# A change to a kernel

A Trainium2 kernel in Tile. Each change is traced through the code before it is run; then its result is given, and at the end why.

## The inputs

From the reference program:

~~~python
D_MODEL = 1024
BATCH = 1
SEQ = 2048
DEPTH = 1
HEAD_DIM = 64
N_Q_HEADS = 8
N_KV_HEADS = 2
Q_PER_KV = N_Q_HEADS // N_KV_HEADS
ATTN_WIDTH = N_Q_HEADS * HEAD_DIM
KV_WIDTH = N_KV_HEADS * HEAD_DIM
WINDOW = 128
ATTN_BLOCK = 128
ROPE_THETA = 10000.0
SSM_HEADS = 8
SSM_HEAD_DIM = 64
SSM_WIDTH = SSM_HEADS * SSM_HEAD_DIM
SSM_GROUPS = 2
HEADS_PER_GROUP = SSM_HEADS // SSM_GROUPS
D_STATE = 128
CONV_WIDTH = 4
CHUNK = 128
CONV_CH = SSM_WIDTH + 2 * SSM_GROUPS * D_STATE
MIX_WIDTH = ATTN_WIDTH + SSM_WIDTH
IN_PROJ = ATTN_WIDTH + 2 * KV_WIDTH + SSM_WIDTH + CONV_CH + SSM_HEADS
D_FF = -(-8 * D_MODEL // (3 * 256)) * 256
N_MOD = 6
EPS = 1e-6
kernel_name = "hymba_swa_sink_ssd_adaln_layer"
~~~

The reference program's inputs, by name, type and shape:

~~~text
x: float32 [1, 2048, 1024]
c: float32 [1, 1024]
positions: int32 [1, 2048]
w_ada: float32 [1, 1024, 6144]
b_ada: float32 [1, 6144]
norm1_w: float32 [1, 1024]
w_in: float32 [1, 1024, 2312]
conv_w: float32 [1, 4, 1024]
conv_b: float32 [1, 1024]
dt_bias: float32 [1, 8]
a_log: float32 [1, 8]
d_skip: float32 [1, 8]
attn_sinks: float32 [1, 8]
ssm_norm_w: float32 [1, 512]
w_out: float32 [1, 1024, 1024]
norm2_w: float32 [1, 1024]
w_gate_up: float32 [1, 1024, 5632]
w_down: float32 [1, 2816, 1024]
final_norm_w: float32 [1024]
~~~

## The kernel

This version passes the check below. Parts that the changes do not touch are left out, as marked.

~~~python
import math
from contextlib import ExitStack, nullcontext
import numpy as np
import concourse.bass as bass
import concourse.tile as tile
from concourse import mybir
from concourse.masks import make_identity
from concourse._compat import with_exitstack
F32 = mybir.dt.float32
F32R = mybir.dt.float32r
I32 = mybir.dt.int32
AF = mybir.ActivationFunctionType
ALU = mybir.AluOpType
P = 128
S = 2048
D = 1024
KT = D // P
T = 512
NB = S // T
NT = T // P
# ... lines 21 to 24 left out
NEG = -1e30
# ... lines 26 to 36 left out
def hymba_layer(ctx, tc, xT, crow, pos, wada, wadk, vecs, rows, wq, wkv, wz, wx, wo, wgu, wd4, wd2, outT):
    nc = tc.nc
    cst = ctx.enter_context(tc.tile_pool(name="cst", bufs=1))
    wt = ctx.enter_context(tc.tile_pool(name="wt", bufs=1))
    fw = ctx.enter_context(tc.tile_pool(name="fw", bufs=1))
    mixing, projecting, widening = ExitStack(), ExitStack(), ExitStack()
    sb = mixing.enter_context(tc.tile_pool(name="mix", bufs=1, side="right"))
    xp = widening.enter_context(tc.tile_pool(name="mxp", bufs=1))
    ip = projecting.enter_context(tc.tile_pool(name="inp", bufs=1, side="right"))
    pp = ctx.enter_context(tc.tile_pool(name="pp", bufs=1, space=bass.MemoryType.PSUM))
    dr = ctx.enter_context(tc.tile_pool(name="dr", bufs=1, space=bass.MemoryType.DRAM))
    def big(tag, bufs, dt=F32, pool=sb):
        return pool.tile([P, T], dt, name=tag, tag=tag, bufs=bufs)
    def pair(tag, bufs, dt=F32R, pool=sb):
        two = pool.tile([P, 2, T], dt, name=tag, tag=tag, bufs=bufs)
        return two[:, 0, :], two[:, 1, :]
    def bank(tag, bufs):
        return pp.tile([P, T], F32, name=tag, tag=tag, bufs=bufs)
    def dense():
        return bank("d", 4)
    def side_bank(i):
        return bank(("am", "at", "sm", "st")[i], 1)
    def tmp():
        return big("t", TMP, pool=fw)
    def sums(pool=fw):
        return big("acc", 1, pool=pool)
    class tiles:
        def __init__(self, pool, n1, n2, n4):
            self.pool, self.n1, self.n2, self.n4 = pool, n1, n2, n4
        def m1(self):
            return small([P, 2 * P], "m1", self.n1, pool=self.pool)
        def m2(self):
            return big("m2", self.n2, pool=self.pool)
        def m4(self):
            return self.pool.tile([P, 2, T], F32R, name="m4", tag="m4", bufs=self.n4)
    common, extra = tiles(sb, M1, M2, M4), tiles(xp, 3, 10, 4)
    def norm_bank():
        return dense()
    def small(shape, name, bufs=2, dt=F32, pool=sb):
        return pool.tile(shape, dt, name=name, tag=name, bufs=bufs)
    def const(shape, name, dt=F32, pool=sb):
        return pool.tile(shape, dt, name=name, tag=name, bufs=1)
    vec = const([P, 124], "vec", pool=cst)
    nc.sync.dma_start(vec, vecs)
    row = const([P, 32], "row")
    nc.sync.dma_start(row, rows.broadcast_to([P, 32]))
    posi = const([P, S // P], "posi", I32, pool=ip)
# ... lines 84 to 87 left out
    dt_bias, a_log, d_skip, sinks = (row[:, i * 8:(i + 1) * 8] for i in range(4))
    ident = const([P, P], "ident", pool=cst)
    make_identity(nc, ident)
    ones = const([P, P], "ones", pool=cst)
    nc.gpsimd.memset(ones, 1.0)
    upper = const([P, P], "upper")
    nc.gpsimd.affine_select(out=upper, in_=ones, pattern=[[1, P]], compare_op=ALU.is_ge, fill=0.0,
                            base=0, channel_multiplier=-1)
    later_f = big("s", 3, pool=fw)[:, 0:P]
    nc.gpsimd.affine_select(out=later_f, in_=ones, pattern=[[-1, P]], compare_op=ALU.is_ge, fill=0.0,
                            base=-1, channel_multiplier=1)
# ... lines 99 to 108 stand in the diff
    nc.gpsimd.memset(halo, 0.0)
    invf = const([P, HALF], "invf", pool=ip)
    freqs = np.float32(ROPE_THETA) ** (-np.arange(HALF, dtype=np.float32) / np.float32(HALF))
    for j in range(HALF):
        nc.gpsimd.memset(invf[:, j:j + 1], float(freqs[j]))
    csil = const([P, D], "csil", pool=ip)
    nc.sync.dma_start(csil, crow.broadcast_to([P, D]))
    def silu_c(i):
        cs, th = csil[:, i * T:(i + 1) * T], common.m2()
# ... lines 118 to 128 stand in the diff
        nc.vector.tensor_tensor_reduce(w, w, csil, 0.5, b_ada[:, i:i + 1], ALU.mult, ALU.add, mod[:, i:i + 1])
    def ada_loads(batch, ws):
        for w, src in zip(ws, wadk[batch]):
            nc.sync.dma_start(w.rearrange("p h t -> p (h t)"), src)
        return ws
    def ada_products(ws, out, ks):
        for k in ks:
            nc.tensor.matmul(out[0:1, :], ccol[:, k:k + 1], ws[k // 2][:, k % 2, :], start=k == 0, stop=k == KT - 1)
    def ada_columns(out, turned, d):
        line = tmp()[0:1, :]
        nc.scalar.copy(line, out[0:1, :])
        for j in range(4):
            nc.tensor.matmul(turned[:, 2 * j:2 * j + 2], line[:, j * P:(j + 1) * P], ones[0:1, 0:2], start=True, stop=True)
        got = turned[:, 0:8].rearrange("p (j k) -> p j k", k=2)[:, :, 0]
        for at, src in ((8 + d, got[:, 0:2]), (d, got[:, 2:4])):
            nc.vector.scalar_tensor_tensor(mod[:, at:at + 2], src, 0.5, b_ada[:, at:at + 2], ALU.mult, ALU.add)
        nc.vector.scalar_tensor_tensor(scl1[:, d:d + 2], mod[:, 8 + d:10 + d], 1.0, n1w[:, d:d + 2], ALU.add, ALU.mult)
    def ada_later(i):
        halves = [slice(0, T), slice(T, D)]
        ws = [big("aw", 2, pool=ip) for _ in halves]
        with tc.issue_after(last_fetched.ins):
            for w, hs in zip(ws, halves):
# ... lines 151 to 157 stand in the diff
        yield
    dsh = const([P, 4], "dsh", pool=cst)
    scl1 = const([P, 8], "scl1", pool=ip)
    scl2 = const([P, 8], "scl2", pool=cst)
    sh1, gate1, sh2, gate2 = (mod[:, i * 8:(i + 1) * 8] for i in (0, 2, 3, 5))
    cos = const([P, S // P, HALF], "cos", pool=ip)
    sin = const([P, S // P, HALF], "sin", pool=ip)
    posf = const([P, S // P], "posf", pool=ip)
    def rope_tables(lo, hi):
        n = (hi - lo) * HALF
        def work():
            return common.m2()[:, 0:n]
# ... lines 170 to 174 left out
        for dst, turn in ((sin, 0.0), (cos, 0.25)):
            k, r = work(), work()
            nc.vector.tensor_scalar(k, ang, 1.0 / (2 * math.pi), turn, ALU.mult, ALU.add)
            nc.vector.tensor_scalar(k, k, ROUND, None, ALU.add)
            nc.vector.tensor_scalar(k, k, ROUND, turn, ALU.subtract, ALU.subtract)
# ... lines 180 to 183 left out
            angles.append((dst, r))
        for dst, r in angles:
            nc.scalar.activation(dst[:, lo:hi, :].rearrange("p t j -> p (t j)"), r, AF.Sin)
    def rsqrt(y, ms, n, eng=nc.vector, tag="rsq", pool=cst):
        scr = small([P, 3, n], tag, 1, pool=pool)
# ... lines 189 to 191 left out
        if eng is nc.gpsimd:
            eng.tensor_scalar(xh, ms, -0.5, 0.0, ALU.mult, ALU.add)
            for _ in range(3):
# ... lines 195 to 199 left out
        for _ in range(3):
# ... lines 201 to 203 left out
    def split(x, into):
        hi, lo = into
        nc.scalar.activation(hi, x, AF.Copy)
        split.last = nc.vector.tensor_tensor(lo, x, hi.bitcast(F32), ALU.subtract)
        return hi, lo
    split_d = {}
    def weight(src, n, key, store):
        two = wt.tile([P, 2, 528], F32R, name="w", tag="w", bufs=SPLIT)
        hi, lo = two[:, 0, :n], two[:, 1, :n]
        if key in split_d:
            nc.sync.dma_start(two[:, :, :n].bitcast(F32), split_d[key])
            return hi, lo
        raw = wt.tile([P, 528], F32, name="raw", tag="raw", bufs=RAW)
        nc.sync.dma_start(raw[:, :n], src)
        nc.scalar.activation(hi, raw[:, :n], AF.Copy)
        nc.gpsimd.tensor_tensor(lo, raw[:, :n], hi.bitcast(F32), ALU.subtract)
        if store:
            split_d[key] = dr.tile([P, 2, n], F32, name="w_" + "_".join(str(k) for k in key))
            nc.sync.dma_start(split_d[key], two[:, :, :n].bitcast(F32))
        return hi, lo
    def mm3(out, ahi, alo, bhi, blo, first, last):
        nc.tensor.matmul(out, ahi, bhi, start=first, stop=False)
        nc.tensor.matmul(out, ahi, blo, start=False, stop=False)
        mm3.last = nc.tensor.matmul(out, alo, bhi, start=False, stop=last)
    def square_into(acc, x, first, eng=nc.gpsimd, tmp=tmp):
        if first:
            nc.scalar.activation(acc, x, AF.Square)
        else:
            sq = tmp()[:, 0:x.shape[1]]
            nc.scalar.activation(sq, x, AF.Square)
            eng.tensor_tensor(acc, acc, sq, ALU.add)
    def rstd(acc, eng=nc.vector, st=None):
        st, n = norm_bank() if st is None else st, acc.shape[1] // P
        for t in range(n):
            nc.tensor.matmul(st[:, 2 * t:2 * t + 2], acc[:, t * P:(t + 1) * P], ones[:, 0:2], start=True, stop=True)
        return root_of(st, n, eng)
    def root_of(st, n, eng=nc.vector):
        ms = small([P, NT], "ms", 1, pool=cst)[:, 0:n]
        nc.vector.tensor_scalar(ms, st[:, 0:2 * n].rearrange("p (t k) -> p t k", k=2)[:, :, 0], 1.0 / D, EPS,
                                ALU.mult, ALU.add)
        y = small([P, NT], "rstd", 5, pool=cst)[:, 0:n]
        rsqrt(y, ms, n, eng)
        return y
    def quick_root(st, n, pool):
        scr = small([P, 4, NT], "qr", 2, pool=pool)
        ms, root, y, a = (scr[:, i, 0:n] for i in range(4))
        nc.vector.tensor_scalar(ms, st[:, 0:2 * n].rearrange("p (t k) -> p t k", k=2)[:, :, 0], 1.0 / D, EPS,
                                ALU.mult, ALU.add)
        nc.scalar.activation(root, ms, AF.Sqrt)
        nc.vector.reciprocal(y, root)
# ... lines 254 to 257 left out
    def spread(y, eng=nc.vector, bc=None):
        dg, n = tmp(), y.shape[1]
        for t in range(n):
            spread.last = eng.tensor_scalar(dg[:, t * P:(t + 1) * P], ident, y[:, t:t + 1], 0.0, ALU.mult, ALU.add)
        bc = (norm_bank() if bc is None else bc)[:, 0:n * P]
        nc.tensor.matmul(bc, ones, dg[:, 0:n * P], start=True, stop=True)
        return bc
    def modulated(x, bc, scale, shift, into):
        h = tmp()
        nc.vector.scalar_tensor_tensor(h, x, scale, bc, ALU.mult, ALU.mult)
        hi, lo = into
        nc.scalar.activation(hi, h, AF.Identity, bias=shift)
        modulated.last = nc.vector.scalar_tensor_tensor(lo, h, shift, hi.bitcast(F32), ALU.add, ALU.subtract)
        return hi, lo
    def load_x(b, d):
        x = tmp()
# ... lines 274 to 277 left out
    taken = [0]
    def operand():
        group = taken[0] // 4 % 3
        taken[0] += 1
        return pair(f"hl{group}", 4, pool=xp if group == 2 else ip)
    def norm1(b, h):
        acc = sums()
        for d in range(KT):
            square_into(acc, load_x(b, d), d == 0)
# ... lines 287 to 293 stand in the diff
    q_d = [dr.tile([P, T], F32, name=f"q{t}") for t in range(S // P)]
    z_d = [dr.tile([P, T], F32, name=f"z{t}") for t in range(S // P)]
    kv_d = [dr.tile([P, 2 * P], F32, name=f"kv{t}") for t in range(S // P)]
    xs_d = [dr.tile([8, P, T], F32, name=f"xs{b}") for b in range(NB)]
    dt_of = {}
    def staged():
        return small([P, 256], "so", 4, pool=ip)
    def rope(dst, src, heads, gt):
        s4 = src.rearrange("p (h two j) -> p h two j", two=2, j=HALF)
        d4 = dst.rearrange("p (h two j) -> p h two j", two=2, j=HALF)
        tm = big("s", 3, pool=fw)[:, :heads * 64]
        t4 = tm.rearrange("p (h two j) -> p h two j", two=2, j=HALF)
        c = cos[:, gt, :].unsqueeze(1).broadcast_to([P, heads, HALF])
        s = sin[:, gt, :].unsqueeze(1).broadcast_to([P, heads, HALF])
        for i in range(2):
            nc.vector.tensor_tensor(d4[:, :, i, :], s4[:, :, i, :], c, ALU.mult)
            nc.vector.tensor_tensor(t4[:, :, i, :], s4[:, :, 1 - i, :], s, ALU.mult)
        for i, op in ((0, ALU.subtract), (1, ALU.add)):
            nc.gpsimd.tensor_tensor(d4[:, :, i, :], d4[:, :, i, :], t4[:, :, i, :], op)
    def tokens(b, h, name, srcs, n, toks, bank_of=lambda i: dense()):
        per = 2 if n == 256 else 1
        banks = [bank_of(i) for i in range(len(toks) // per)]
        plan = [(i, t, banks[i // per][:, i % per * n:i % per * n + n]) for i, t in enumerate(toks)]
        for kp in range(KT // 2):
            whi, wlo = weight(srcs[kp], 2 * n, (name, kp), b == (0 if name[0] == "z" else 1) and toks[-1] == NT - 1)
            for e in range(2):
                k, cs = 2 * kp + e, slice(e * n, (e + 1) * n)
                for i, t, out in plan:
                    ts = slice(t * P, (t + 1) * P)
                    mm3(out, h[k][0][:, ts], h[k][1][:, ts], whi[:, cs], wlo[:, cs],
                        k == 0 and i % per == 0, k == KT - 1 and i % per == per - 1)
            if kp < KT // 2 - 1 and (per == 2 or kp % 2):
# ... lines 326 to 337 stand in the diff
        for k in range(KT):
            ws, e, ends = first_ws[k // 2], k % 2, (k == 0, k == KT - 1)
            cs, kvs = slice(e * 256, e * 256 + 256), slice(e * 264, e * 264 + 264)
            for t in range(NT):
                ts = slice(t * P, (t + 1) * P)
                for c in range(2):
                    mm3(qb[t][:, c * 256:c * 256 + 256], h[k][0][:, ts], h[k][1][:, ts], ws[c][0][:, cs], ws[c][1][:, cs],
                        ends[0] and c == 0, ends[1] and c == 1)
            for t in range(2):
                ts = slice(t * P, (t + 1) * P)
                mm3(kb[t][:, 0:264], h[k][0][:, ts], h[k][1][:, ts], ws[2][0][:, kvs], ws[2][1][:, kvs], *ends)
            yield
        for t, ps in enumerate(qb):
            q = extra.m2()
            rope(q, ps, 8, t)
            nc.sync.dma_start(q_d[t], q)
        for t, ps in enumerate(kb):
            key_value(0, t, ps)
    def key_value(b, t, ps):
        kv = staged()
        rope(kv[:, 0:P], ps[:, 0:P], 2, b * NT + t)
        nc.scalar.copy(kv[:, P:2 * P], ps[:, P:2 * P])
        nc.vector.tensor_tensor(dt_of[b][:, t, :], ps[:, 2 * P:2 * P + 8], dt_bias, ALU.add)
        nc.sync.dma_start(kv_d[b * NT + t], kv)
    def keys_values(b, h, halves=(0, 1), bank_of=lambda i: dense()):
        if b and 0 in halves:
            dt_of[b] = small([P, NT, 8], "dt", 3)
        for half in halves:
            for t, ps in (yield from tokens(b, h, "kv", wkv, 264, (2 * half, 2 * half + 1), bank_of)):
                key_value(b, t, ps)
            yield
    def convolved(b, h):
        for c in range(8):
            ps = dense()
            for half in range(2):
                if half:
                    yield
                whi, wlo = weight(wx[c, half], T, ("x", c, half), b == 0)
                for i in range(4):
                    k = 4 * half + i
                    ws = slice(i * P, (i + 1) * P)
                    mm3(ps, whi[:, ws], wlo[:, ws], h[k][0], h[k][1], k == 0, k == KT - 1)
            cin = small([P, T + 3], "cin", 2, pool=ip)
            nc.gpsimd.tensor_copy(cin[:, 0:3], halo[:, c, :])
            nc.scalar.copy(cin[:, 3:T + 3], ps)
            nc.gpsimd.tensor_copy(halo[:, c, :], cin[:, T:T + 3])
            cv, th, o = big("s", 3, pool=fw), big("s", 3, pool=fw), big("sx", 2, pool=ip)
            nc.scalar.activation(cv, cin[:, 0:T], AF.Identity, scale=conv_w[:, c, 0:1], bias=conv_b[:, c:c + 1])
            nc.scalar.activation(th, cin[:, 1:1 + T], AF.Copy, scale=conv_w[:, c, 1:2])
            nc.vector.scalar_tensor_tensor(cv, ps, conv_w[:, c, 3:4], cv, ALU.mult, ALU.add)
            nc.vector.scalar_tensor_tensor(th, cin[:, 2:2 + T], conv_w[:, c, 2:3], th, ALU.mult, ALU.add)
            nc.gpsimd.tensor_tensor(cv, cv, th, ALU.add)
            nc.scalar.activation(th, cv, AF.Tanh)
            nc.vector.scalar_tensor_tensor(o, th, 1.0, cv, ALU.add, ALU.mult)
# ... lines 392 to 411 stand in the diff
        scr = tmp()
        u, r, s2, po, av = (scr[:, i * NT * 8:(i + 1) * NT * 8] for i in range(5))
        dt, a = small([P, NT, 8], "dtv", 1), av.rearrange("p (t h) -> p t h", h=8)
        dtf, af = dt.rearrange("p t h -> p (t h)"), a.rearrange("p t h -> p (t h)")
        nc.vector.scalar_tensor_tensor(u, x32, -1.0, x32, ALU.mult, ALU.max)
        nc.scalar.activation(u, u, AF.Exp, scale=-1.0)
        nc.vector.tensor_scalar(r, u, 2.0, None, ALU.add)
        nc.vector.reciprocal(r, r)
        nc.vector.tensor_tensor(u, u, r, ALU.mult)
# ... lines 421 to 427 left out
        nc.vector.tensor_tensor(a, dt, neg_a.unsqueeze(1).broadcast_to([P, NT, 8]), ALU.mult)
        ahi = small([P, NT, 8], "ahi", 1, F32R)
        alo = small([P, NT, 8], "alo", 1)
        nc.vector.tensor_copy(ahi, a)
        nc.vector.tensor_tensor(alo, a, ahi.bitcast(F32), ALU.subtract)
        yield
        ps = bank("st", 1)
        nc.tensor.matmul(ps[:, 0:32], upper, af, start=True, stop=True)
        nc.tensor.matmul(ps[:, 32:64], later, af, start=True, stop=True)
        nc.tensor.matmul(ps[:, 64:96], ones, af, start=True, stop=True)
        ex = small([P, 3, NT, 8], "ex", 1)
        nc.scalar.activation(ex.rearrange("p k t h -> p (k t h)"), ps[:, 0:96], AF.Exp)
        return dt, ahi, alo, ex
    def bc64(v):
        return v.unsqueeze(2).broadcast_to([P, 8, 64])
    def by_head(x):
        return x.rearrange("p (h d) -> p h d", d=64)
    def attentions(b, m):
# ... lines 446 to 464 stand in the diff
            nc.sync.dma_start(q, q_d[b * NT + t])
            return q, kv
        held, nxt = None, load(0)
        for _ in range(3 if b == 0 else 0):
            yield
# ... lines 470 to 483 stand in the diff
            qT = m.m4()
            qhi, qlo = qT[:, 0, :], qT[:, 1, :]
            nc.scalar.activation(qhi, ps, AF.Copy, scale=0.125)
            nc.vector.scalar_tensor_tensor(qlo, ps, 0.125, qhi.bitcast(F32), ALU.mult, ALU.subtract)
# ... lines 488 to 538 stand in the diff
        nc.vector.tensor_scalar(nm, mx, -1.0, None, ALU.mult)
        nc.vector.tensor_tensor(es, sinks, nm, ALU.add)
        for i in range(8):
            sm = sms[i // 2][:, i % 2, 0:ns, :]
            nc.scalar.activation(sm, sm, AF.Exp, bias=nm[:, i:i + 1], accum_out=den[:, i:i + 1])
        nc.scalar.activation(es, es, AF.Exp)
        nc.vector.tensor_tensor(den, den, es, ALU.add)
        nc.vector.reciprocal(den, den)
        for i in range(8):
# ... lines 548 to 554 stand in the diff
        ps = ps[:, :2 * P * ns].rearrange("p (b k) -> p b k", k=P)
        hi, lo = (pT[i][:, 0:2 * ns, at, :] for i in range(2))
        nc.scalar.activation(hi, ps, AF.Copy)
        nc.vector.tensor_tensor(lo, ps, hi.bitcast(F32), ALU.subtract)
    def values(out, pT, slots, half):
        po = bank("am", 1)[:, 0:2 * P]
        for s, slot in enumerate(slots):
            for r in range(2):
                b = 2 * s + r
                vhi, vlo = (v_ring[:, at:at + P] for at in (slot * 192 + r * 64, (2 + slot) * 192 + r * 64))
                phi, plo = (pT[i][:, b].rearrange("p j q -> p (j q)") for i in range(2))
                mm3(po, vhi, vlo, phi, plo, b == 0, b == 2 * len(slots) - 1)
        nc.scalar.copy(out[:, half * 2 * P:(half + 1) * 2 * P], po)
    def ssds(b, stepping, m):
        def load(t):
            xl = m.m4().bitcast(F32).rearrange("p h t -> p (h t)").rearrange("p (c t) -> p c t", c=8)
            z, ts = m.m2(), slice(t * P, (t + 1) * P)
            nc.sync.dma_start(xl, xs_d[b][:, :, ts].rearrange("c p t -> p c t"))
            nc.sync.dma_start(z, z_d[b * NT + t])
            return [xl[:, c, :] for c in range(8)], z
        nxt = load(0)
        dt, ahi, alo, ex = yield from stepping
# ... lines 577 to 579 left out
        def factors(t, g):
            hs, u = slice(4 * g, 4 * g + 4), m.m4()
# ... lines 582 to 587 left out
        def decays(u, cbt):
            sg = bank("sm", 1)
            nc.tensor.matmul(sg, later_r, u[0], start=True, stop=False)
            nc.tensor.matmul(sg, later_r, u[1], start=False, stop=True)
            dm = m.m2()
# ... lines 593 to 596 left out
        def turned(y, o, ts):
            ps = bank("st", 1)
# ... lines 599 to 601 left out
            for c in range(4):
                nc.scalar.activation(o3[:, c, :], ps[:, c * P:(c + 1) * P], AF.Copy, scale=snw[:, c:c + 1])
            nc.sync.dma_start(dst[4:8, :, ts].rearrange("c p t -> p c t"), o3)
        for t in range(NT):
            ts = slice(t * P, (t + 1) * P)
            x, z = nxt
            ecs, edte, etot = (ex[:, i, t, :] for i in range(3))
            u = factors(t, 0)
            ps = bank("st", 1)
            for c in range(4):
                nc.tensor.transpose(ps[:, c * P:(c + 1) * P], x[c], ident)
            xdt, xsd, xdte = m.m2(), m.m2(), m.m2()
# ... lines 614 to 616 left out
            ps = bank("sm", 1)
# ... lines 618 to 623 left out
            ps = bank("st", 1)
# ... lines 625 to 627 left out
            nc.scalar.copy(btok, ps[:, 0:2 * P])
# ... lines 629 to 634 left out
            ms.append(decays(u, cbt[:, 1, :]))
            if t + 1 < NT:
                nxt = load(t + 1)
            old = carry["state"]
            if old is not None:
                y = m.m2()
                yo = bank("st", 1)
# ... lines 642 to 649 left out
            st = bank("st", 1)
            for g in range(2):
                nc.tensor.matmul(st[:, g * 256:(g + 1) * 256], btok[:, g * P:(g + 1) * P],
                                 xdte[:, g * 256:(g + 1) * 256], start=True, stop=True)
            new = big("state", 2)
            if old is not None:
                nc.gpsimd.tensor_tensor(by_head(new), by_head(old), bc64(etot), ALU.mult)
                nc.vector.tensor_tensor(new, new, st, ALU.add)
            else:
                nc.vector.tensor_copy(new, st)
            carry["state"] = new
            yield
            yd = bank("sm", 1)
# ... lines 663 to 667 left out
            ss = small([P, 2], "ss", 1)
            o = m.m2()
# ... lines 670 to 673 left out
            rs = small([P, 2], "rs", 2)
            rsqrt(rs, ss, 2, nc.gpsimd, "rss", sb)
            for g in range(2):
                gs = slice(g * 256, (g + 1) * 256)
                nc.scalar.activation(y[:, gs], y[:, gs], AF.Copy, scale=rs[:, g:g + 1])
            out = (y, o, ts)
# ... lines 680 to 683 left out
    def mixed(b, mix, cs, into):
        for c in cs:
            m = tmp()
            nc.sync.dma_start(m, spill[b][c])
            mix.append(split(m, into(c)))
    def out_proj(b, y_of, mix, bank_of, acc, norm=None, each=lambda c: None):
        for c in range(KT):
            ps = bank_of(c)
            for half in range(2):
                if half:
                    yield
                whi, wlo = weight(wo[c, half], T, ("o", c, half), b == 0)
                for i in range(4):
                    k = 4 * half + i
                    ws = slice(i * P, (i + 1) * P)
                    mm3(ps, whi[:, ws], wlo[:, ws], mix[k][0], mix[k][1], k == 0, k == KT - 1)
            x = tmp()
            nc.sync.dma_start(x, xT[b, c])
            nc.vector.scalar_tensor_tensor(x, ps, gate1[:, c:c + 1], x, ALU.mult, ALU.add)
            nc.sync.dma_start(mid[b][c], x)
            square_into(acc, x, c == 0)
            each(c)
            yield
        def root():
            y_of[b] = rstd(acc, st=norm and norm())
        if norm is None:
            pending.append([4, root])
        else:
            for _ in range(2):
                yield
            root()
        yield
    act_d = [dr.tile([NF, 2, P, T], F32, name=f"act{s}") for s in range(2)]
    flip = [0]
    def lower(lo, x, hi):
        flip[0] += 1
        eng = nc.vector if flip[0] % 2 else nc.gpsimd
        eng.tensor_tensor(lo, x, hi.bitcast(F32), ALU.subtract)
    def halves(x, eng):
# ... lines 723 to 725 left out
        eng.tensor_tensor(lo, x, hi.bitcast(F32), ALU.subtract)
        return hi, lo
    def load_w(src):
        raw = wt.tile([P, 528], F32, name="raw", tag="raw", bufs=RAW)[:, 0:T]
        nc.sync.dma_start(raw, src)
        return raw
    def operand_tiles(ops, pool, names):
        for n in names:
            ops[n] = [pair("b", 4 * len(names), pool=pool) for _ in range(4)]
    def scaled(s, k, bc, which):
        h = {}
        for i, j in which:
            d = k + 4 * i
            x = h[i, j] = tmp()
            scaled.last = nc.sync.dma_start(x, mid[2 * s + j][d])
            nc.vector.scalar_tensor_tensor(x, x, scl2[:, d:d + 1], bc[j], ALU.mult, ALU.mult)
        return h
    def shifted(into, x, sh):
        hi, lo = into
        nc.scalar.activation(hi, x, AF.Identity, bias=sh)
        nc.vector.scalar_tensor_tensor(lo, x, sh, hi.bitcast(F32), ALU.add, ALU.subtract)
    def kept(into, x, eng=nc.gpsimd):
        hi, lo = into
        nc.scalar.activation(hi, x, AF.Copy)
        eng.tensor_tensor(lo, x, hi.bitcast(F32), ALU.subtract)
    def shift_of(k, i):
        return sh2[:, k + 4 * i:k + 4 * i + 1]
    def operands_first(s, ops, bc):
        for k in range(4):
            h = scaled(s, k, bc, ((0, 0), (1, 0)))
# ... lines 756 to 758 left out
    def operands_between(s, ops, bc):
        for k in range(4):
            h = scaled(s, k, bc, ((0, 0), (0, 1)))
            nc.vector.tensor_tensor(h[0, 1], h[0, 1], h[0, 0], ALU.subtract)
            kept(ops["t1"][k], h[0, 1])
            yield
    def operands_last(s, ops, bc):
        for k in range(4):
            h = scaled(s, k, bc, ((1, 1), (0, 1), (0, 0), (1, 0)))
            shifted(ops["b22"][k], h[1, 1], shift_of(k, 1))
            t3, t2, t4 = h[0, 1], h[0, 0], h[1, 0]
            nc.vector.scalar_tensor_tensor(t3, h[1, 1], dsh[:, k:k + 1], h[0, 1], ALU.add, ALU.subtract)
# ... lines 771 to 773 left out
            nc.vector.scalar_tensor_tensor(t4, h[1, 0], shift_of(k, 1), t2, ALU.add, ALU.subtract)
            kept(ops["t4"][k], t4)
            yield
    def product(out, a, b, first, ks=range(4)):
        for k in ks:
            ks = slice(k * P, (k + 1) * P)
            ahi, alo = a[0][:, ks], a[1][:, ks]
            bhi, blo = b[k]
            nc.tensor.matmul(out, ahi, bhi, start=first and k == 0, stop=False, skip_group_check=True)
            nc.tensor.matmul(out, ahi, blo, start=False, stop=False, skip_group_check=True)
            mm3.last = nc.tensor.matmul(out, alo, bhi, start=False, stop=k == 3, skip_group_check=True)
    def quad(s, f, ops, banks, fresh, behind):
        with tc.issue_after(scaled.last.ins) if behind else nullcontext():
            a11, a21, a22, a12 = (load_w(wgu[f, u, half]) for u, half in ((0, 0), (1, 0), (1, 1), (0, 1)))
# ... lines 788 to 806 left out
        nc.scalar.activation(g1, pa, AF.Tanh, scale=0.5)
# ... lines 808 to 819 left out
        def turn(i):
            if not fresh:
                out, w, name, new = turns[i]
                product(out, w, ops[name], new)
# ... lines 824 to 832 left out
        nc.scalar.activation(g2, c12, AF.Tanh, scale=0.5)
# ... lines 834 to 844 left out
    def acts(b, g, dn):
        got = []
# ... lines 847 to 854 left out
    def down(b, dn, x_pool):
# ... lines 856 to 861 left out
        for at_group, g in enumerate(order):
# ... lines 863 to 865 left out
            def columns(c, ts, w, at, sq=None):
# ... lines 867 to 875 left out
                elif sq is not None:
                    n2, m = tmp()[:, 0:x.shape[1]], x.shape[1] // P
                    nc.scalar.activation(n2, x, AF.Square)
                    for t in range(m):
                        nc.tensor.matmul(sq[:, 2 * t:2 * t + 2], n2[:, t * P:(t + 1) * P], ones[:, 0:2],
                                         start=c == 0 and t == 0, stop=c == KT - 1 and t == m - 1,
                                         skip_group_check=True)
            def final(ts, acc, last=False):
                y = rstd(acc[:, ts], st=side_bank(2)) if b < NB - 1 else quick_root(acc, ts.stop // P - ts.start // P, x_pool)
                yield
                bc = spread(y, bc=side_bank(3))
# ... lines 887 to 907 left out
            for part, ts in enumerate(parts):
# ... lines 909 to 913 left out
                if b == NB - 1:
                    drain(final(ts, acc, part == 1))
# ... lines 916 to 920 left out
        for _ in side:
            pass
    def opening():
# ... lines 924 to 939 left out
        def rows_of(d, tile):
            got = [tile().rearrange("p h t -> p (h t)").bitcast(F32) for _ in range(2)]
# ... lines 942 to 975 left out
        for _ in range(4):
            taken[0] += 1
            spare.append(ip.tile([P, 2, T], F32R, name="hl0", tag="hl0", bufs=4).bitcast(F32))
# ... lines 979 to 981 left out
        st, line = side_bank(1), side_bank(0)
# ... lines 983 to 986 left out
        bc = spread(root_of(st, NT), bc=side_bank(1))
# ... lines 988 to 1003 left out
        raws.append(fetched(3))
# ... lines 1005 to 1011 left out
        rope_tables(0, NT)
# ... lines 1013 to 1021 left out
    def rest_of_ada():
        for i in (*range(16, 24), *range(32, 40), *range(24, 32), *range(40, 48)):
            yield from ada_later(i)
            if i == 39:
                nc.vector.scalar_tensor_tensor(scl2, mod[:, 32:40], 1.0, n2w, ALU.add, ALU.mult)
            if i == 31:
                nc.vector.tensor_tensor(dsh, sh2[:, 4:8], sh2[:, 0:4], ALU.subtract)
        nc.vector.tensor_scalar(gate2, gate2, 0.5, None, ALU.mult)
    y_of, sides, due, pending, ada_rest = {}, [], [0.0], [], []
    def tick(ratio):
        for entry in list(pending):
            entry[0] -= 1
            if entry[0] == 0:
                pending.remove(entry)
# ... lines 1036 to 1043 left out
    def beside(main, ratio):
        for i, _ in enumerate(main):
# ... lines 1046 to 1054 left out
        live = list(gens)
# ... lines 1056 to 1065 left out
    def norm_ahead(b, at):
        h = []
        g = norm1(b, h)
        next(g)
        pending.extend([[n, lambda: next(g)] for n in at])
        return h
    def take(g, n):
        for _ in range(n):
            next(g)
    with tc.manual_schedule(engines={mybir.EngineType.PE}):
        with tc.issue_after(first_done.ins):
            drain(main)
            rest = rest_of_ada()
# ... lines 1079 to 1085 stand in the diff
        sides.append(att)
        run(convolved(0, h), 0.5)
        run(gated(0, h), 0.5)
# ... lines 1089 to 1095 stand in the diff
        run(convolved(1, h), MIX)
        run(gated(1, h), MIX)
        mix1 = both(attentions(1, common), ssds(1, stepping[1], extra))
        sides.append(mix1)
        h = nxt
# ... lines 1101 to 1107 stand in the diff
        g = gated(2, h)
        take(g, 4)
        for _ in range(4):
            tick(MIX)
        mixed(0, mix, range(KT), lambda c: operand())
        run(g, MIX)
        run(out_proj(0, y_of, mix, lambda c: dense(), sums()), MIX)
        h = nxt
        run(queries(3, h), MIX)
        mix = []
        finish(mix1)
        sides.append(attentions(2, common))
        run(keys_values(3, h, (0,)), 0.5)
        mixed(1, mix, range(KT), lambda c: operand() if c % 2 else halved(extra.m4()))
        run(keys_values(3, h, (1,)), 0.5)
        prepared(3)
        run(out_proj(1, y_of, mix, lambda c: dense(), sums()), 0.5)
# ... lines 1125 to 1127 left out
        bcs, ops = [spread(y_of[0], bc=side_bank(2))], {}
        operand_tiles(ops, bp, ("b11", "b21", "t1"))
        firsts = operands_first(0, ops, bcs)
        for i in beside(convolved(3, h), 0.5):
            if i == 8:
                bcs.append(spread(y_of[1], bc=side_bank(3)))
# ... lines 1134 to 1140 left out
    sides.extend([attentions(3, common), ssds(2, stepping[2], common), ssds(3, stepping[3], common)])
    projecting.close()
    def quads(s, ops, banks, behind, before_last=None):
        for f in range(NF):
            if before_last and f == NF - 1:
                before_last()
            yield from quad(s, f, ops, banks(f), f == 0, f == behind)
    bp = early.enter_context(tc.tile_pool(name="b0l", bufs=1, reuse_waits="tile"))
    operand_tiles(ops, bp, ("b22", "t3", "t2", "t4"))
    main = quads(0, ops, lambda f: [dense() for _ in range(4)], 1)
    next(main)
    drain(operands_last(0, ops, bcs))
    for _ in beside(main, RATIO_UP):
# ... lines 1154 to 1160 left out
    def output(b, each=lambda c: None):
        yield from out_proj(b, y_of, mixes[b], lambda c: side_bank(c % 2), sums(op), lambda: side_bank(2), each)
    def loaded(b, c):
        mixed(b, mixes[b], (c,), lambda c: pair("mo", 11, pool=op))
    def first_output():
        for c in range(KT):
# ... lines 1167 to 1169 left out
        yield from output(2, lambda c: loaded(3, c - 5) if c > 4 else None)
    def second_output():
        for c in range(3, KT):
# ... lines 1173 to 1175 left out
        yield from output(3)
    def first_operands():
        bc = big("bc", 1, pool=op)
        nc.scalar.copy(bc, spread(y_of[2], bc=side_bank(3)))
        yield from operands_first(1, ops, [bc])
    def last_operands():
        bcs = [spread(y_of[2 + j], bc=side_bank(j)) for j in range(2)]
# ... lines 1183 to 1188 left out
    with tc.tile_pool(name="b1", bufs=1, reuse_waits="tile") as bp, ExitStack() as late:
# ... lines 1190 to 1203 left out
        for i, _ in enumerate(quads(1, ops, lambda f: [side_bank(i) if f % 2 else dense() for i in range(4)], 0, next_acts)):
# ... lines 1205 to 1252 left out
def kernel(**inputs):
# ... lines 1254 to 1259 left out
    got = r.results[0]["out_0_dram"]
    return np.ascontiguousarray(got.transpose(0, 3, 1, 2)).reshape(1, S, D)
~~~

## The check

Each version is built for the chip and then run in the instruction-level simulator with its race detector on. The run must end, and the outputs must be finite and agree with the reference within bounds. A version can fail by a data race, a semaphore race, a deadlock, NaN or inf, wrong values, a read of memory that it has not written, or a refusal by the build. The simulator fills memory that was never written with NaN and refuses most reads of bytes that still belong to an earlier tile. Tile gives a tile its slot at its first write; tiles of one tag take their slots in the order in which the code first writes them, while other ready work may be reordered; a deadlock over slots is found when the kernel is built. The race detector takes semaphore waits and drains, with what follows from them, as order. Queue order serves between TensorE's matmuls and transposes, except in the row-tile case below; on another engine it does not order a compute instruction's write after an earlier compute instruction's read, whatever the distance. It also counts as data races, when nothing orders them, two engines on one PSUM bank and 32-partition quadrant, reads included; two matmuls from different row tiles of one tiling mode into one bank and quadrant; and two Pool instructions in which different Q7 cores both read or both write the same 16 partitions, the cores being counted from each operand's start partition. A wait on an engine's compute instruction covers its earlier compute instructions. Most reads of SBUF or PSUM bytes last written under another tensor's name are refused, padding included.

## Change 1, to the kernel above

~~~diff
--- before.py
+++ after.py
@@ -99,10 +99,11 @@
     later_r = const([P, P], "later_r", F32R)
     nc.vector.tensor_copy(later_r, later_f)
     later = later_r.bitcast(F32)
-    amask = const([P, 2 * P], "amask")
+    amask = const([P, 3 * P], "amask")
     nc.gpsimd.memset(amask, 0.0)
-    nc.gpsimd.affine_select(out=amask[:, 0:P], in_=amask[:, 0:P], pattern=[[1, P]], compare_op=ALU.is_ge,
-                            fill=NEG, base=-1, channel_multiplier=-1)
+    for before in (amask[:, 0:P], amask[:, 2 * P:3 * P]):
+        nc.gpsimd.affine_select(out=before, in_=before, pattern=[[1, P]], compare_op=ALU.is_ge, fill=NEG, base=-1,
+                                channel_multiplier=-1)
     nc.gpsimd.affine_select(out=amask[:, P:2 * P], in_=amask[:, P:2 * P], pattern=[[-1, P]],
                             compare_op=ALU.is_ge, fill=NEG, base=0, channel_multiplier=1)
     halo = const([P, 8, 3], "halo", pool=ip)
@@ -118,11 +119,10 @@
         nc.scalar.activation(th, cs, AF.Tanh, scale=0.5)
         nc.vector.scalar_tensor_tensor(cs, th, 1.0, cs, ALU.add, ALU.mult)
     def silu_columns():
-        th = small([P, KT], "csc", 1, pool=ip)
+        th = tmp()[:, 0:KT]
         nc.scalar.activation(th, ccol, AF.Tanh, scale=0.5)
         nc.vector.scalar_tensor_tensor(ccol, th, 1.0, ccol, ALU.add, ALU.mult)
     mod = const([P, 48], "mod", pool=cst)
-    part = const([P, 48], "part", pool=ip)
     def ada(i, m):
         w = m().rearrange("p h t -> p (h t)").bitcast(F32)
         nc.sync.dma_start(w, wada[i])
@@ -151,7 +151,7 @@
                 nc.sync.dma_start(w, wada[i, :, hs])
         for _ in range(3):
             yield
-        m, pt = mod[:, i:i + 1], part[:, i:i + 1]
+        m, pt = mod[:, i:i + 1], small([P, 1], "part", 2, pool=ip)
         with tc.issue_after(first_done.ins):
             for w, hs, src, dst in zip(ws, halves, (b_ada[:, i:i + 1], pt), (pt, m)):
                 nc.vector.tensor_tensor_reduce(w, w, csil[:, hs], 0.5, src, ALU.mult, ALU.add, dst)
@@ -287,7 +287,9 @@
         yield
         y = rstd(acc)
         yield
-        bc = spread(y)
+        bc = big("bc", 1, pool=xp)
+        nc.scalar.copy(bc, spread(y))
+        yield
         for d in range(KT):
             h.append(modulated(load_x(b, d), bc, scl1[:, d:d + 1], sh1[:, d:d + 1], operand()))
         yield
@@ -326,12 +328,32 @@
                 yield
         return [(t, out) for _, t, out in plan]
     def queries(b, h):
-        for part in range(2):
-            for t, ps in (yield from tokens(b, h, f"q{part}", wq[part], 256, range(NT))):
-                q = staged()
-                rope(q, ps, 4, b * NT + t)
-                nc.sync.dma_start(q_d[b * NT + t][:, part * 256:part * 256 + 256], q)
-            yield
+        yield from two_parts(b, h, "q", wq, lambda part, t, ps: query(b, part, t, ps))
+    def query(b, part, t, ps):
+        q = staged()
+        rope(q, ps, 4, b * NT + t)
+        nc.sync.dma_start(q_d[b * NT + t][:, part * 256:part * 256 + 256], q)
+    def two_parts(b, h, name, src, done):
+        store, banks = b == (0 if name == "z" else 1), [None, None]
+        for kh in range(2):
+            for part in range(2):
+                if kh == 0:
+                    banks[part] = [dense(), dense()]
+                outs = [banks[part][t // 2][:, t % 2 * 256:t % 2 * 256 + 256] for t in range(NT)]
+                for kp in (2 * kh, 2 * kh + 1):
+                    whi, wlo = weight(src[part][kp], 512, (f"{name}{part}", kp), store)
+                    for e in range(2):
+                        k, cs = 2 * kp + e, slice(e * 256, (e + 1) * 256)
+                        for t, out in enumerate(outs):
+                            ts = slice(t * P, (t + 1) * P)
+                            mm3(out, h[k][0][:, ts], h[k][1][:, ts], whi[:, cs], wlo[:, cs],
+                                k == 0 and t % 2 == 0, k == KT - 1 and t % 2 == 1)
+                    if kp % 2 == 0:
+                        yield
+                if kh:
+                    for t, out in enumerate(outs):
+                        done(part, t, out)
+                yield
     def first_columns(h):
         dt_of[0] = small([P, NT, 8], "dt", 3)
         qb, kb = [dense(), dense(), side_bank(2), side_bank(3)], [dense(), dense()]
@@ -392,20 +414,18 @@
             nc.sync.dma_start(xs_d[b][c], o)
             yield
     def gated(b, h):
-        for part in range(2):
-            for t, ps in (yield from tokens(b, h, f"z{part}", wz[part], 256, range(NT))):
-                z, th = staged(), big("s", 3, pool=fw)[:, 0:256]
-                nc.scalar.activation(th, ps, AF.Tanh, scale=0.5)
-                nc.vector.scalar_tensor_tensor(z, th, 1.0, ps, ALU.add, ALU.mult)
-                nc.sync.dma_start(z_d[b * NT + t][:, part * 256:part * 256 + 256], z)
-            yield
+        def gate(part, t, ps):
+            z, th = staged(), big("s", 3, pool=fw)[:, 0:256]
+            nc.scalar.activation(th, ps, AF.Tanh, scale=0.5)
+            nc.vector.scalar_tensor_tensor(z, th, 1.0, ps, ALU.add, ALU.mult)
+            nc.sync.dma_start(z_d[b * NT + t][:, part * 256:part * 256 + 256], z)
+        yield from two_parts(b, h, "z", wz, gate)
     spill = [dr.tile([8, P, T], F32, name=f"mix{b}") for b in range(NB)]
     mid = [dr.tile([8, P, T], F32, name=f"mid{b}") for b in range(NB)]
     carry = {"state": None}
     neg_a = const([P, 8], "neg_a")
-    k_ring = const([P, 2, 2, 2, P], "k_ring", F32R)
+    k_ring = const([P, 2, 2, P], "k_ring", F32R)
     v_ring = const([P, 4 * 192 + 64], "v_ring", F32R)
-    nc.gpsimd.memset(k_ring.bitcast(F32), 0.0)
     nc.gpsimd.memset(v_ring.bitcast(F32), 0.0)
     def steps(b):
         x32 = dt_of[b].rearrange("p t h -> p (t h)")
@@ -446,19 +466,20 @@
         late = []
         def values_of(sms, slots, t):
             got = {}
-            def turn(j):
-                if j % 2 == 0:
-                    got["pT"] = [m.m4().rearrange("p h t -> p (h t)").rearrange("p (b j k) -> p b j k", b=4, j=2)
-                                 for _ in range(2)]
-                transposed(sms[j], got["pT"], len(slots), j % 2)
-            def sums(half):
+            def turn(half):
+                pT = [m.m4().rearrange("p h t -> p (h t)").rearrange("p (b j k) -> p b j k", b=4, j=2)
+                      for _ in range(2)]
+                for j in range(2):
+                    transposed(sms[2 * half + j], pT, len(slots), j)
+                yield
                 if half == 0:
                     got["out"] = m.m2()
-                values(got["out"], got["pT"], slots, half)
+                values(got["out"], pT, slots, half)
                 if half:
                     nc.sync.dma_start(spill[b][0:4, :, t * P:(t + 1) * P].rearrange("c p t -> p c t"),
                                       got["out"].rearrange("p (c t) -> p c t", c=4))
-            return turn, sums
+                yield
+            return turn
         def load(t):
             q, kv = m.m2(), m.m1()
             nc.sync.dma_start(kv, kv_d[b * NT + t])
@@ -470,14 +491,12 @@
         for t in range(NT):
             gt, (q, kv) = b * NT + t, nxt
             slot = gt % 2
-            slots = [slot] if gt == 0 else [1 - slot, slot]
+            slots = [0] if gt == 0 else [0, 1]
+            mask = amask[:, P:2 * P] if gt == 0 else amask[:, (1 - slot) * P:(3 - slot) * P]
             ps = bank("am", 1)
             nc.tensor.transpose(ps[:, 0:P], kv[:, 0:P], ident)
-            for r in range(2):
-                rs = slice(r * 64, (r + 1) * 64)
-                nc.scalar.copy(k_ring[rs, 0, slot, r, :], ps[rs, 0:P])
-                nc.vector.tensor_tensor(k_ring[rs, 1, slot, r, :], ps[rs, 0:P],
-                                        k_ring[rs, 0, slot, r, :].bitcast(F32), ALU.subtract)
+            nc.scalar.copy(k_ring[:, 0, slot, :], ps[:, 0:P])
+            nc.vector.tensor_tensor(k_ring[:, 1, slot, :], ps[:, 0:P], k_ring[:, 0, slot, :].bitcast(F32), ALU.subtract)
             ps = bank("at", 1)
             for j in range(4):
                 nc.tensor.transpose(ps[:, j * P:(j + 1) * P], q[:, j * P:(j + 1) * P], ident)
@@ -488,51 +507,48 @@
             st = small([P, 4, 8], "ast", 1)
             yield
             sms = []
-            for j in range(4):
+            for pair_of in range(2):
+                sms.extend(scores(m, st, qhi, qlo, slots, mask, pair_of))
+                if pair_of:
+                    probabilities(st, sms, slots)
+                    if t + 1 < NT:
+                        nxt = load(t + 1)
+                yield
                 if held:
-                    held[0](j)
-                sms.append(scores(m, st, qhi, qlo, slots, j))
-                if j == 3:
-                    probabilities(st, sms, slots)
-                if j == 2 and t + 1 < NT:
-                    nxt = load(t + 1)
-                yield
-                if held and j % 2:
-                    held[1](j // 2)
-                    if j == 1:
-                        yield
+                    yield from held(pair_of)
             load_values(kv, slot)
-            if held:
-                yield
             held = values_of(sms, slots, t)
-        for j in range(4):
-            held[0](j)
-            yield
-            if j % 2:
-                held[1](j // 2)
-                yield
+        for half in range(2):
+            yield from held(half)
     def load_values(kv, slot):
         v = kv[:, P:2 * P].rearrange("p (r d) -> p r d", d=64)
         vhi, vlo = (v_ring[:, at:at + 256].rearrange("p (r d) -> p r d", d=P)[:, :, 0:64]
                     for at in (slot * 192, (2 + slot) * 192))
         nc.scalar.copy(vhi, v)
         nc.gpsimd.tensor_tensor(vlo, v, vhi.bitcast(F32), ALU.subtract)
-    def scores(m, st, qhi, qlo, slots, j):
+    def scores(m, st, qhi, qlo, slots, mask, pair_of):
         mx = st[:, 0, :]
         ns = len(slots)
-        mask = amask[:, (2 - ns) * P:].rearrange("p (s k) -> p s k", k=P)
-        sc = bank("am", 1)[:, :2 * P * ns]
-        js = slice(j * P, (j + 1) * P)
-        for i, slot in enumerate(slots):
-            mm3(sc[:, 2 * P * i:2 * P * (i + 1)], qhi[:, js], qlo[:, js],
-                *(k_ring[:, h, slot].rearrange("p r k -> p (r k)") for h in range(2)), True, True)
-        sc = sc.rearrange("p (s r k) -> p s r k", r=2, k=P)
-        sm = m.m2().rearrange("p (r s k) -> p r s k", r=2, k=P)
-        for r in range(2):
-            i = 2 * j + r
-            nc.vector.tensor_tensor_reduce(sm[:, r, 0:ns, :], sc[:, :, r, :], mask, 1.0, sinks[:, i:i + 1],
-                                           ALU.add, ALU.max, mx[:, i:i + 1])
-        return sm
+        mask = mask.rearrange("p (s k) -> p s k", k=P)
+        banks = [bank("am", 1), bank("at", 1)]
+        for e in range(2):
+            js = slice((2 * pair_of + e) * P, (2 * pair_of + e + 1) * P)
+            for n, (q, h) in enumerate(((qhi, 0), (qhi, 1), (qlo, 0))):
+                for r in range(2):
+                    rs = slice(r * 64, (r + 1) * 64)
+                    nc.tensor.matmul(banks[r][:, 2 * e * P:(2 * e + ns) * P], q[rs, js],
+                                     k_ring[rs, h, 0:ns, :].rearrange("p s k -> p (s k)"), start=e == 0 and n == 0,
+                                     stop=e == 1 and n == 2, skip_group_check=True)
+        sms = []
+        for e in range(2):
+            sm = m.m2().rearrange("p (r s k) -> p r s k", r=2, k=P)
+            for r in range(2):
+                i = 2 * (2 * pair_of + e) + r
+                sc = banks[r][:, 2 * e * P:(2 * e + ns) * P].rearrange("p (s k) -> p s k", k=P)
+                nc.vector.tensor_tensor_reduce(sm[:, r, 0:ns, :], sc, mask, 1.0, sinks[:, i:i + 1],
+                                               ALU.add, ALU.max, mx[:, i:i + 1])
+            sms.append(sm)
+        return sms
     def probabilities(st, sms, slots):
         mx, nm, den, es = (st[:, i, :] for i in range(4))
         ns = len(slots)
@@ -548,7 +564,7 @@
             sm = sms[i // 2][:, i % 2, 0:ns, :]
             nc.scalar.activation(sm, sm, AF.Copy, scale=den[:, i:i + 1])
     def transposed(sm, pT, ns, at):
-        ps = bank("at", 1)
+        ps = bank(("am", "at")[at], 1)
         for s in range(ns):
             for r in range(2):
                 nc.tensor.transpose(ps[:, (2 * s + r) * P:(2 * s + r + 1) * P], sm[:, r, s, :], ident)
@@ -1079,7 +1095,7 @@
             ada_rest.append(rest)
             run(keys_values(0, h, (1,), side_bank), 0)
             with tc.issue_after(last_fetched.ins):
-                nxt = norm_ahead(1, (11, 15))
+                nxt = norm_ahead(1, (11, 14, 15))
             pending.append([3, lambda: rope_tables(NT, S // P)])
         prepared(0)
         att = attentions(0, common)
@@ -1089,7 +1105,7 @@
         sides[:] = [both(att, ssds(0, stepping[0], extra))]
         mix0 = sides[0]
         h = nxt
-        nxt = norm_ahead(2, (16, 22))
+        nxt = norm_ahead(2, (16, 20, 22))
         run(queries(1, h), MIX)
         run(keys_values(1, h), MIX)
         prepared(1)
@@ -1101,7 +1117,7 @@
         run(queries(2, h), MIX)
         run(keys_values(2, h), MIX)
         prepared(2)
-        nxt = norm_ahead(3, (16, 22))
+        nxt = norm_ahead(3, (6, 12, 22))
         run(convolved(2, h), MIX)
         finish(mix0)
         mix = []
~~~

### Trace

1. The hunks, in order.
 - `amask` grows from 2P to 3P columns, with the "previous" triangle at both ends.
 - `silu_columns` takes its temporary from `tmp()`. `part` becomes a [P,1] tile, tag "part", bufs 2, in `ip`.
 - `norm1` copies the spread row to SBUF (`bc`, pool `xp`) and gains a yield.
 - `queries` and `gated` go through `two_parts`, which loops over K halves outside parts. It touches tag "d", the weight keys and `staged`.
 - `k_ring` loses its zero-padded r dimension and its memset.
 - `attentions`, `scores` and `transposed` now work in pairs on banks "am" and "at", with 64-row matmuls.
 - The `norm_ahead` offsets become (11,14,15), (16,20,22) and (6,12,22).

2. Mask and ring. For gt=0, `slots=[0]` and the mask is columns P:2P, the causal block. For gt=1, slot=1, the mask is 0:2P, [previous, current], and ring slot 0 holds token block 0. For gt=2, slot=0, the mask is P:3P, [current, previous]. For gt=15, slot=1, it is 0:2P again. `values` enumerates `[0, 1]`, so probability block s meets value slot s. Is an unwritten `k_ring` byte read once the memset is gone? `nc.scalar.copy(k_ring[:, 0, slot, :], ps[:, 0:P])` and the subtract beside it fill all 128 partitions of the slot. gt=0 reads only `0:1`, and gt=1 reads both after both are written. Closed.

3. Score matmuls. Operands `q[rs, js]` and `k_ring[rs, h, 0:ns, :]` both start at partition 0 or 64, and N is 128 or 256. Row tile 0 writes only `banks[0]` ("am") and row tile 64 only `banks[1]` ("at"), so different row tiles never share a bank here. The three products are qhi·khi, qhi·klo and qlo·khi. `start=e == 0 and n == 0` clears the bank's bits. The Trainium skill (PSUM page) says a matmul without the flag overwrites where the bit is clear, so e=1, n=0 overwrites columns 2P onward and n=1,2 add. The old padded product for group r used only rows `rs`, so the values agree. The VectorE reads come after both e groups, and Tile orders the two engines by bank. Later full-height transposes in the same tag wait for those readers. Closed.

4. Slots of m2 in attention. Does scoring a pair before turning the held pair need too many? The 4 held maps plus 2 new make 6. After `held(0)` there are 2 held + 2 new + out = 5, and pair 1 brings 7. The seventh must have a slot before `held(1)` frees any, since "am" is released only by its reduces. `M2` is in left-out lines. However, `ssds(2, stepping[2], common)` holds z, xdt, xsd, xdte, two results of `decays`, and the next z. It then writes y, which reads the "st" bank that the `xdte` product needs next. That use already requires 8. The loaded next q makes attention's eighth, and nothing in `held(1)` waits for it. The m4 count stays at qT plus two pT. Closed.

5. Values. `load_values(kv, slot)` still follows both halves of `held`, so the older slot is overwritten after its last use. In `turn`, "am" and "at" carry the transposes, then "am" carries `po`. Each is evacuated by copies that precede the next use. Closed.

6. Small tiles. `pt` is written by the first reduce and read as seed by the second; both are tracked accesses of one tile, and two slots rotate in order. `tmp()[:, 0:KT]` is written by Tanh before its read. `bc` is written by `nc.scalar.copy` before `modulated` reads it. Space: `amask` adds 512 bytes per partition, `bc` adds 2048 in `xp`, and `k_ring` gives back 2048. The totals cannot be formed.

7. `two_parts` values. Bank t//2 holds two 256-column outputs. `k == 0 and t % 2 == 0` starts each bank once, and the K order is kp 0,1 for both parts, then 2,3 for both. Each bank keeps its bits, since no foreign start touches it. Stores occur for all four kp at b=1 (q) or b=0 (z). Numerically sound.

8. Dense banks. `dense()` is `bank("d", 4)`. At kh=0 part 0 takes 2 banks and part 1 takes 2 more. None has its last write before kh=1. From part 1's first matmuls until part 0's kh=1 results are evacuated, all four slots are held across yields. Does any yield in that window run code that takes a fifth?
 The yields of one call are:
 - Y1 after part 0 kp 0, and Y2 after part 0 kp 1.
 - Y3 after part 1 kp 0, and Y4 after part 1 kp 1.
 - Y5 to Y8 for kh=1.
 Two banks are held at Y1 and Y2, and four at Y3, Y4 and Y5.

9. Norm work against that window, taking one `tick` per yield as `for i, _ in enumerate(main)` suggests.
 - Norm 1: 11, 14 and 15 fall in `convolved(0)`'s 16 yields.
 - Norm 2: `queries(1)` gives 8 and `keys_values(1)` gives 4, so 16, 20 and 22 fall in `convolved(1)`.
 - Norm 3: 6 and 12 fall in `convolved(2)`. `take(g, 4)` then leaves four banks held, and the four ticks are 17 to 20. 22 falls in the rest of `g`, where only `modulated` runs, reading SBUF `bc` and taking no bank.
 The new offsets close these three.

10. The other pending user of "d" is `out_proj`: with `norm is None` it does `pending.append([4, root])`, and `root` calls `rstd(acc, st=norm and norm())`. st is then None, so `norm_bank()` returns `dense()`. After `out_proj(0, ...)` the next main work is `run(queries(3, h), MIX)`. The counter:
 - 4 at the append, and the closing `yield` of `out_proj` ticks it to 3.
 - Y1 of `queries(3)`: 2. Y2: 1. Y3: 0, so `root` is issued.
 At Y3 part 1 has already written kp 0 into both its banks, so all four slots hold unfinished sums.

11. Can the fifth tile get a slot some other way? The block is under `tc.manual_schedule(engines={mybir.EngineType.PE})`, so TensorE keeps code order. The `rstd` matmuls into `st` stand before part 1 kp 1 and before all kh=1 matmuls. A "d" slot is freed only after `done(part, t, out)`, which reads sums ended by kh=1 matmuls queued behind `rstd`. That is a cycle. The old `queries` held two banks at that tick, so a slot was available. `root` after `out_proj(1)` lands in `convolved(3)`, which holds one bank at a time, and is harmless.

12. Sensitivity. The bodies of `tick` after `pending.remove(entry)` and of `beside` are left out. A tick count one lower would land at Y4, inside the window too. One higher would land at Y2, with a free slot. The printed `enumerate(main)` loop supports Y3.

13. Weighing. Masks, row tiles, has-written bits, m2 slots and the moved norms all close. What remains is the delayed `root` of `out_proj(0)`, which asks for a fifth "d" bank while `queries(3)` holds four across K halves. The forecast is a slot deadlock, found when the kernel is built.

Verdict before the run: it deadlocks (chance of passing: 13 in 100).

### Result

The version deadlocked.

~~~text
DeadlockException: Deadlock detected!
Tile cin_8076 (needed by I-8077, InstTensorCopy from kernel.py::403) is waiting for a slot of tag 'cin' (without tag= or offset=, a tile's tag is its name) of pool 'inp' (bufs=2); all of that tag's slots are held by cin_7912, cin_8006.
Tile m1_8212 (needed by I-8213, InstDMACopy from kernel.py::485) is waiting for a slot of tag 'm1' (without tag= or offset=, a tile's tag is its name) of pool 'mix' (bufs=3); all of that tag's slots are held by m1_7133, m1_7428, m1_7718.
Tile d_6869 (needed by I-6870, InstMatmult from kernel.py::238) is waiting for a slot of tag 'd' (without tag= or offset=, a tile's tag is its name) of pool 'pp' (bufs=4); all of that tag's slots are held by d_6749, d_6750, d_6841, d_6842.
Tile w_7115 (needed by I-7116, InstDMACopy from kernel.py::214) is waiting for a slot of tag 'w' (without tag= or offset=, a tile's tag is its name) of pool 'wt' (bufs=6); all of that tag's slots are held by w_6889, w_6915, w_6944, w_7010, w_7036, w_7101.
If the tiles on a line above must be live at the same time, raise bufs= for their tag or give some of them another tag.
  line 1274, in kernel: build(nc, arrays)
  line 1267, in build: with tile.TileContext(nc, schedule_with_timeline_sim=True) as tc:
~~~

## Trying a fix

Steps 10 and 11 found it. `d_6869`, at line 238, is the `st` tile of `rstd`; `d_6749`, `d_6750`, `d_6841` and `d_6842` are the unfinished parts of `queries(3)`. The `cin`, `m1` and `w` lines likely follow from the blocked TensorE order. The root needs a tick with a free bank.

~~~diff
--- before.py
+++ after.py
@@ -724,5 +724,5 @@
             y_of[b] = rstd(acc, st=norm and norm())
         if norm is None:
-            pending.append([4, root])
+            pending.append([3, root])
         else:
             for _ in range(2):
~~~

The root moves from Y3 to Y2, where `queries(3)` holds two `d` banks. The `rstd` bank is the third; part 1's second bank can reuse it after `tensor_scalar` in `root_of`, which depends on no later matmul. After `out_proj(1)` the root likely still falls in `convolved(3)`. The offset rests on the unprinted `tick` body, but the tile numbers fit Y3 before the patch. The main risk is a later slot shortage, such as `m2`, that this deadlock hid. Chance of passing: 77 in 100.

The patched version passed the check.

The run confirms that the deadlock is gone and that it hid no second fault that the check finds; the patched version was not run on a chip. The patch cures the fault and keeps the whole change. It gives up one tick of delay before each delayed root (those of `out_proj(0)` and `out_proj(1)`), and part 1's second bank may have to wait for `tensor_scalar` in `root_of`. The forecast leaned on the left-out body of `tick`. No other printed place needs mending.

## Why change 1 failed

The rule comes from the code: under `manual_schedule` TensorE keeps code order, so a matmul that needs a new "d" tile must find a slot that is free, or that is freed by work not queued behind it. Sums left open across a yield hold their slots against every callback that runs there.

Before the change, `queries` finished one part before it began the next. It held at most two "d" banks at any yield, so the delayed `root` of `out_proj(0)` had a slot wherever its count ran out.

On a chip. The build stops while the instructions are being ordered, so no program exists and nothing reaches a chip.

The trace in hindsight. The forecast was right, by the real cause. Steps 8, 10 and 11 decided it, and they hold.

Step 9's tick per yield and step 12's doubt rested on left-out bodies. The ids of the message settle the tick: between d_6842 and d_6869 stand 26 ids, which is a weight tile, its load and 24 matmuls, one kp of one part. That is Y3, not Y2 or Y4.

Step 4 leaned on the unseen `M2` and on left-out lines of `ssds`, and step 6 could form no totals. The patched version leaves those lines alone and passes, which supports both. The trace named no second fault, and the run showed none.

To carry over. When a loop interchange makes a generator hold every PSUM slot of a tag across its yields, count the yields to each deferred callback that takes a bank of that tag, including callbacks queued by earlier stages, and check that each lands where a slot is free or can be freed ahead of it in TensorE order.
